# A change to a kernel

A Trainium2 kernel in raw Bass. Each change is traced through the code before it is run; then its result is given, and at the end why.

## The inputs

From the reference program:

~~~python
D_MODEL = 1024
BATCH = 1
SEQ = 1024
DEPTH = 1
DEC_BATCH = 8
DEC_SEQ = 8
PAST_LEN = 1024
PAGE_SIZE = 128
MIX_W = D_MODEL
ATTN_W = MIX_W // 2
POOL_W = MIX_W - ATTN_W
HEAD_DIM = 64
N_HEADS = ATTN_W // HEAD_DIM
N_KV_HEADS = 2
HEADS_PER_KV = N_HEADS // N_KV_HEADS
SCALE = HEAD_DIM ** -0.5
ROT_DIM = HEAD_DIM // 4
ROPE_THETA = 500000.0
CMP_LEN = 32
CMP_STRIDE = 16
CMP_HID = HEAD_DIM
SEL_BLOCK = 64
SEL_TOPN = 16
WINDOW = 512
Q_BLOCK = 128
FORCE_BONUS = 1000.0
POOL_WINDOWS = (2, 4, 8, 16)
N_POOL_GROUPS = len(POOL_WINDOWS)
POOL_CH = POOL_W // N_POOL_GROUPS
POOL_HIST = max(POOL_WINDOWS) - 1
N_MEM = 256
MEM_HEADS = 4
MEM_HEAD_DIM = 128
MEM_W = MEM_HEADS * MEM_HEAD_DIM
D_FF = 4 * D_MODEL
EPS = 1e-6
KV_W = 2 * N_KV_HEADS * HEAD_DIM
IN_SPLITS = (ATTN_W, ATTN_W + KV_W, ATTN_W + 2 * KV_W, ATTN_W + 3 * KV_W, ATTN_W + 3 * KV_W + 3 * N_HEADS)
N_IN = ATTN_W + 3 * KV_W + 3 * N_HEADS + POOL_W
kernel_name = 'nsa_pool_hybrid_decode_step'
~~~

The reference program's inputs, by name, type and shape:

~~~text
x_prompt: float32 [1, 1024, 1024]
x_sample: float32 [8, 8, 1024]
cache_cmp_kv: float32 [1, 80, 128, 2, 2, 64]
cache_sel_kv: float32 [1, 80, 128, 2, 2, 64]
cache_win_kv: float32 [1, 8, 512, 2, 2, 64]
state_pool: float32 [1, 8, 15, 512]
cache_mem_kv: float32 [1, 8, 256, 2, 4, 128]
page_table: int32 [8, 8]
mem_prompt: float32 [1, 256, 1024]
w_in: float32 [1, 1024, 1816]
pe_cmp: float32 [1, 2, 32, 64]
w_cmp1: float32 [1, 2, 2048, 64]
w_cmp2: float32 [1, 2, 64, 64]
w_pool: float32 [1, 4, 128, 128]
g_attn_out: float32 [1, 512]
pool_scale: float32 [1, 512]
w_out: float32 [1, 1024, 1024]
g_norm1: float32 [1, 1024]
g_norm2: float32 [1, 1024]
g_mem: float32 [1, 1024]
w_mq: float32 [1, 1024, 512]
w_mkv: float32 [1, 1024, 1024]
w_mo: float32 [1, 512, 1024]
g_norm3: float32 [1, 1024]
w_up: float32 [1, 1024, 4096]
w_down: float32 [1, 4096, 1024]
g_final: float32 [1024]
~~~

## The kernel

This version passes the check below. Parts that the changes do not touch are left out, as marked.

~~~python
from contextlib import ExitStack
import numpy as np
import concourse.bass as bass
from concourse import mybir
F32 = mybir.dt.float32
F32R = mybir.dt.float32r
I32 = mybir.dt.int32
ALU = mybir.AluOpType
ACT = mybir.ActivationFunctionType
AX = mybir.AxisListType
P = 128
DM = 1024
SEQ = 1024
DB, DT = 8, 8
PAST = 1024
PAGE = 128
# ... lines 17 to 26 left out
NCMP = NCH - 1
# ... lines 28 to 32 left out
EPS = 1e-6
NT = SEQ // P + 1
KC = DM // P
NEG = -1e30
TOK = SEQ + DB * DT
def rows_of(i):
    return P if i < NT - 1 else DB * DT
class Phase:
# ... lines 41 to 43 left out
    def sb(self, name, shape, dt=F32, side=None):
        return self.ctx.enter_context(self.nc.sbuf_tensor(f"{self.tag}_{name}", shape, dt, side=side))
    def ps(self, name, shape):
        return self.ctx.enter_context(self.nc.psum_tensor(f"{self.tag}_{name}", shape, F32))
    def sem(self, name):
        s = self.nc.alloc_semaphore(f"{self.tag}_{name}")
        self.sems.append(s)
        return s
# ... lines 52 to 57 left out
        self.eng, self.sem, self.n = eng, sem, 0
# ... lines 59 to 62 left out
def project(nc, tag, ident, table, t, o, yq, q_rot, x_of, ahead, s_mem, s_kv):
# ... lines 64 to 67 left out
    MEM = NMEM // P
    tiles = [0, n_s] + list(range(1, n_s))
    n = MEM + len(tiles)
    sources = [mem[i] for i in range(MEM)] + [x_of(i) for i in tiles]
    rows = [P] * MEM + [rows_of(i) for i in tiles]
# ... lines 73 to 76 left out
    RAW = 4
# ... lines 78 to 81 left out
    with ExitStack() as ctx:
        ph = Phase(nc, ctx, tag)
# ... lines 84 to 91 left out
        gT = ph.sb("gT", [P, 2, KC])
        stat = ph.sb("stat", [P, 2, n])
# ... lines 94 to 97 left out
        s_w = [ph.sem(f"weight_slot{k}_loaded") for k in range(RAW)]
# ... lines 99 to 107 left out
        s_sum = ph.sem("squares_summed")
        s_ms = ph.sem("mean_square_made")
        s_sd = ph.sem("root_taken")
        s_xn = ph.sem("x_scaled")
        s_tr = ph.sem("x_transposed")
# ... lines 113 to 161 left out
        with nc.Block() as block:
# ... lines 163 to 198 left out
            def _(act):
# ... lines 200 to 202 left out
                def square_sum(j):
# ... lines 204 to 212 left out
                    nc.scalar.activation(yq[0:r, y_of[j], 0:DM], x_t[0:r, j % 2, :], ACT.Square,
                                         accum_out=stat[0:r, 0, j:j + 1]).then_inc(s_sum, 1)
# ... lines 215 to 457 left out
def pool_branch(nc, t, ident, x_of, mT, y_new, w_raw, s_w, s_pool, p_pool, s_st, gain, s_gain):
# ... lines 459 to 463 left out
    with ExitStack() as ctx:
        ph = Phase(nc, ctx, "pool")
# ... lines 466 to 470 left out
        junk = ph.sb("junk", [P, DM])
        gT = ph.sb("gT", [P, KC])
        stat = ph.sb("stat", [P, 4, NT])
# ... lines 474 to 485 left out
        s_c = ph.sem("constants_loaded")
        s_sum = ph.sem("squares_summed")
        s_ms = ph.sem("mean_square_made")
        s_sd = ph.sem("root_taken")
        s_xn = ph.sem("x_scaled")
        s_tr = ph.sem("x_transposed")
# ... lines 492 to 515 left out
        with nc.Block() as block:
# ... lines 517 to 615 left out
            def _(act):
                act.dma_start(gT[:, :], t["g_norm1"][0].rearrange("(c p) -> p c", p=P),
                              allow_slow_non_contiguous=True).then_inc(s_g, 16)
                def square_sum(i):
# ... lines 620 to 626 left out
                    nc.scalar.activation(junk[0:r, :], x_t[0:r, i % XS, :], ACT.Square,
                                         accum_out=stat[0:r, 0, i:i + 1]).then_inc(s_sum, 1)
                    act.wait_ge(s_ms, i + 1)
                    nc.scalar.activation(stat[0:r, 2, i:i + 1], stat[0:r, 1, i:i + 1], ACT.Sqrt).then_inc(s_sd, 1)
                def hi(i):
                    r = rows_of(i)
                    for h in range(2):
                        act.wait_ge(s_tr, 2 * i + h + 1)
                        nc.scalar.copy(xT_hi[:, 4 * h:4 * h + 4, i * P:i * P + r], psT[h][:, :, 0:r]).then_inc(s_th, 1)
                def weight_hi(c):
# ... lines 637 to 639 left out
                    nc.scalar.mul(w_hi[:, c, :], slots[:, c % WS, :], gT[:, c:c + 1]).then_inc(s_hi, 1)
# ... lines 641 to 652 left out
                def write_mix(g):
                    for k, (a, b) in enumerate(cols):
                        n = 3 * groups.index(g) + k
                        act.wait_ge(s_mix, n + 1)
                        nc.scalar.copy(mT[:, g, a:b], psM[n % 2][:, 0:b - a]).then_inc(s_m, 1)
# ... lines 658 to 704 left out
            def _(dve):
                chain = Chain(dve, s_dve)
                def scale_x(i):
                    r = rows_of(i)
                    dve.wait_ge(s_sum, i + 1)
                    nc.vector.tensor_scalar(stat[0:r, 1, i:i + 1], stat[0:r, 0, i:i + 1], 1.0 / DM, EPS,
                                            ALU.mult, ALU.add).then_inc(s_ms, 1)
                    dve.wait_ge(s_sd, i + 1)
# ... lines 713 to 773 left out
                dve.wait_ge(s_c, 48)
# ... lines 775 to 777 left out
CMP_RAW = 3
N_SP = 4
class CompressInputs:
    def __init__(self, nc, ctx, t, table):
        ph = Phase(nc, ctx, "cmpin")
        self.t, self.table = t, table
        self.raw = [ph.sb(f"raw{k}", [P, 4, 2, 2 * NG, HD], side="right") for k in range(CMP_RAW - 1)]
# ... lines 785 to 787 left out
        self.s_raw = [ph.sem(f"pages_slot{k}_loaded") for k in range(CMP_RAW)]
        self.s_raw_act = [ph.sem(f"last_page_slot{k}_loaded") for k in range(CMP_RAW)]
        self.s_raw_pool = [ph.sem(f"late_pages_slot{k}_loaded") for k in range(CMP_RAW)]
        self.s_sel = [ph.sem(f"sample{b}_selected_pages_loaded") for b in range(2)]
        self.phase = ph
        self.s_c = ph.sem("weights_loaded")
        self.s_pl = ph.sem("pe_loaded")
    def load_pages(self, eng, q, pages, loaded):
        cache = self.t["cache_cmp_kv"][0].rearrange("n (p r) u g d -> n p (r u g d)", r=2)
        half = PAGE // 2
        for n in pages:
            page = eng.value_load(self.table[0:1, q * DB + n:q * DB + n + 1], min_val=0, max_val=cache.shape[0] - 1)
            dst = self.raw[q % CMP_RAW][half * (n % 2):half * (n % 2) + half, n // 2].rearrange("p r c d -> p (r c d)")
            eng.dma_start(dst, cache[bass.DynSlice(page, 1)].rearrange("a p f -> (a p) f")
                          ).then_inc(loaded[q % CMP_RAW], 16)
# ... lines 803 to 813 left out
    def load_ahead(self, eng):
        self.load_pages(eng, 0, range(PAST // PAGE), self.s_raw)
        for c in range(2):
            for r in range(2):
                src = self.t["w_cmp1"][0, c].rearrange("(r j p) h -> r p j h", r=2, p=P)[r]
                eng.dma_start(self.w1[:, c, :, r, :], src).then_inc(self.s_c, 16)
            for k in range(2):
                eng.dma_start(self.w2[:, c, k * HD:(k + 1) * HD], self.t["w_cmp2"][0, c]).then_inc(self.s_c, 16)
# ... lines 822 to 825 left out
def compress(nc, t, ident, ahead, o, ck_s, cv_s, ck_hi, ck_lo, cv_p, s_stored, n_stored):
    n_seq = DB + 1
    n_j = STRIDE // 2
    n_pages = PAST // PAGE
    RAW = CMP_RAW
    w1, w2, pe_t, s_raw, s_c, s_pl = ahead.w1, ahead.w2, ahead.pe_t, ahead.s_raw, ahead.s_c, ahead.s_pl
    batches = [range(a, min(a + 2, n_seq)) for a in range(0, n_seq, 2)]
    n_b = len(batches)
    with ExitStack() as ctx:
        ph = Phase(nc, ctx, "cmp")
        ahead.raw.append(ph.sb("raw2", [P, 4, 2, 2 * NG, HD]))
        raw = ahead.raw
        pairs = ph.sb("paired", [P, 2, 4, 2 * NG, 2, HD])
# ... lines 839 to 846 left out
        psT = [ph.ps(f"psT{k}", [P, 4, P]) for k in range(3)]
        psU = [ph.ps(f"psU{k}", [P, 2, NG, 2, NCH]) for k in range(2)]
        psV = [ph.ps(f"psV{k}", [HD, 4, 2 * HD]) for k in range(2)]
        psP = ph.ps("psP", [P, 512])
        psE = psP[0:HD, 256:258]
        out_p = psP[:, 0:256].rearrange("p (a g n) -> p a g n", a=2, g=NG)
        s_pair = ph.sem("columns_paired")
        s_first = ph.sem("first_columns_paired_by_vector")
        s_tr = ph.sem("tile_transposed")
# ... lines 856 to 872 left out
        def paired(q):
            return 4 * (q + 1) - 2
        with nc.Block() as block:
            @block.sync
            def _(sp):
                for q in range(RAW - 1, DB):
# ... lines 879 to 885 stand in the diff
                for b, q in enumerate((DB - 2, DB - 1)):
                    sp.wait_ge(s_pair, paired(q))
                    ahead.load_selected(sp, b)
            @block.gpsimd
# ... lines 890 to 901 stand in the diff
                        pool.wait_ge(ahead.s_raw_pool[q % RAW], 16 * by_pool)
                        pool.wait_ge(ahead.s_raw_act[q % RAW], 16 * by_act)
                    for k in range(4 if q else 2):
                        if q >= 2:
# ... lines 906 to 916 stand in the diff
                    for k in range(4):
                        u = 4 * q + k
                        if q == 0 and k >= 2:
                            pe.wait_ge(s_first, k - 1)
                        else:
                            pe.wait_ge(s_pair, u + 1 if q == 0 else u - 1)
                        if u >= 3:
                            pe.wait_ge(s_rl, u - 2)
                        for cg in range(2 * NG):
                            m = nc.tensor.transpose(psT[u % 3][:, cg, :], pairs[:, q % 2, k, cg].rearrange("p r d -> p (r d)"),
                                                    ident[:, :])
                        m.then_inc(s_tr, 1)
# ... lines 929 to 942 left out
                for v in range(n_b):
# ... lines 944 to 946 left out
                    if v == 1:
                        pe.wait_ge(s_c, 16 * 8)
# ... lines 949 to 973 left out
            def _(act):
                def hi(q):
                    v = q // 2
                    for k in range(4):
                        u = 4 * q + k
                        act.wait_ge(s_tr, u + 1)
# ... lines 980 to 984 left out
                def weight_hi(c):
                    act.wait_ge(s_c, 16 * 8)
                    nc.scalar.copy(w1_hi[:, c, :, :], w1[:, c, :, :, :].rearrange("p j r h -> p j (r h)")).then_inc(s_wh, 1)
                def load_last_page(q):
                    if RAW - 1 <= q < DB:
                        if q >= RAW:
                            act.wait_ge(s_pair, paired(q - RAW))
                            act.wait_ge(s_first, 2)
# ... lines 993 to 1030 left out
            def _(dve):
                chain = Chain(dve, s_dve)
                dve.wait_ge(s_raw[0], 16 * n_pages)
                for k in range(2, 4):
                    nc.vector.tensor_copy(pairs[:, 0, k], raw[0][:, k].rearrange("p r c d -> p c r d")).then_inc(s_first, 1)
# ... lines 1036 to 1107 left out
def sample_attention(nc, t, ident, table, ahead, o, yq, q_rot, ck_s, cv_s):
    R = NH * DT
# ... lines 1110 to 1113 left out
    with ExitStack() as ctx:
        ph = Phase(nc, ctx, "smp")
# ... lines 1116 to 1129 left out
        stat = ph.sb("stat", [R2, 2, 16])
# ... lines 1131 to 1138 left out
        s_c = ph.sem("constants_loaded")
# ... lines 1140 to 1203 left out
        with nc.Block() as block:
            def load_pages(eng, first, b, queue_sem):
                if b >= KV:
                    eng.wait_ge(s_o, (b - KV) // 2 + 1)
                for n in range(first, PAST // PAGE, 2):
                    page = eng.value_load(table[0:1, b * DB + n:b * DB + n + 1], min_val=0,
                                          max_val=cache.shape[0] - 1)
                    eng.dma_start(sel_of(b)[:, n, :], cache[bass.DynSlice(page, 1)].rearrange("a p f -> (a p) f")
                                  ).then_inc(queue_sem[b % KV], 16)
# ... lines 1213 to 1499 left out
def prompt_attention(nc, t, ident, yq, q_rot, ck_hi, ck_lo, cv_p, aT):
# ... lines 1501 to 1553 left out
    with ExitStack() as ctx:
        ph = Phase(nc, ctx, "att")
# ... lines 1556 to 1567 left out
        stat = ph.sb("stat", [P, 2 * HPG, 16])
# ... lines 1569 to 1582 left out
        s_c = ph.sem("constants_loaded")
# ... lines 1584 to 1620 left out
        with nc.Block() as block:
# ... lines 1622 to 1663 left out
            def _(pe):
                def product(u, arg):
# ... lines 1666 to 1669 left out
                    rows = NCMP if branch == 2 else P
# ... lines 1671 to 1682 left out
                rows = sample_rows(yq)
# ... lines 1684 to 1759 left out
            def _(act):
                act.wait_ge(s_c, 16)
                nc.scalar.copy(identR[:, :], ident[:, :]).then_inc(s_mr, 1)
# ... lines 1763 to 1766 left out
                for kind, arg in steps():
# ... lines 1768 to 1779 left out
                    elif kind == "sel exp":
# ... lines 1781 to 1786 left out
                        nc.scalar.activation(prob[:, slot, 0:nsel], flatA[:, a0:a0 + nsel], ACT.Exp, bias=stat[:, slot, 1:2],
                                             accum_out=stat[:, slot, 5:6]).then_inc(s_ea, 1)
                    elif kind == "win exp":
# ... lines 1790 to 1797 left out
                        nc.scalar.activation(prob[:, slot, P_CMP0:P_COLS], flatB[:, b1:b1 + NCH], ACT.Exp,
                                             bias=stat[:, slot, 0:1], accum_out=stat[:, slot, 4:5]).then_inc(s_eb, 1)
# ... lines 1800 to 1814 left out
            def _(dve):
# ... lines 1816 to 1824 left out
                nc.vector.reciprocal(flat_gate, flat_gate).then_inc(s_g, 1)
                dve.wait_ge(s_g, 1)
                for kind, arg in steps():
# ... lines 1828 to 1865 left out
                    elif kind == "scale":
# ... lines 1867 to 1873 left out
                        chain(nc.vector.reciprocal(st[:, 8:11], st[:, 4:7]))
# ... lines 1875 to 1887 left out
                    elif kind == "drain":
                        u = arg[0]
                        i, g = units[u]
                        dve.wait_ge(s_oc, u + 1)
                        halves = psO[:, :, :].rearrange("p (m e) t -> p e m t", e=2)
# ... lines 1893 to 1899 stand in the diff
        w_lo = ph.sb("w_lo", [P, KC, DM], F32R)
        ones = ph.sb("ones", [P, 1])
        sq = ph.sb("sq", [P, 2, KC, P])
        both = ph.sb("both", [P, 2, 2, P])
        low = ph.sb("low", [DB * DT, 2, 2, 512])
        mixg = ph.sb("mixg", [P, KC, P])
        m_hi = ph.sb("m_hi", [P, 2, KC, P], F32R)
# ... lines 1907 to 1912 stand in the diff
        s_one = ph.sem("ones_written")
        s_x = ph.sem("x_loaded")
        s_sq = ph.sem("squares_made")
        s_pair = ph.sem("square_slices_paired")
# ... lines 1917 to 1919 left out
        s_ms = ph.sem("mean_squares_made")
        s_sd = ph.sem("roots_taken")
        s_mg = ph.sem("gain_applied")
        s_mh = ph.sem("mix_hi_made")
# ... lines 1924 to 1929 stand in the diff
        def rows(j):
            return rows_of(tiles[j])
        def cols(j):
            return slice(tiles[j] * P, tiles[j] * P + rows(j))
        with nc.Block() as block:
            @block.sync
            def _(sp):
                for j in range(NT):
                    sp.dma_start(x[0:rows(j), tiles[j], :], x_of(tiles[j])).then_inc(s_x, 16)
                flat = raw[:, :, :].rearrange("p c n -> p (c n)")
                sp.wait_ge(s_hi, KC // 2)
                sp.wait_ge(s_lo, KC // 2)
                sp.dma_start(flat[:, 0:KC * AW].rearrange("p (c n) -> p c n", c=KC),
                             t["w_mq"][0].rearrange("(c p) n -> p c n", p=P)).then_inc(s_next[0], 16)
                sp.wait_ge(s_hi, KC)
                sp.wait_ge(s_lo, KC)
                sp.dma_start(flat[:, KC * AW:2 * KC * AW].rearrange("p (c n) -> p c n", c=MH),
                             t["w_mo"][0].rearrange("(c p) n -> p c n", p=P)).then_inc(s_next[1], 16)
                sp.wait_ge(s_pool_stored, 16 * (DB + 2))
# ... lines 1949 to 1954 stand in the diff
                    parts = sq[:, j % 2, :, 0:r].rearrange("p (k e f) t -> p k e f t", k=2, e=2)
                    nc.gpsimd.tensor_tensor(parts[:, :, 0], parts[:, :, 0], parts[:, :, 1], ALU.add).then_inc(s_pair, 1)
                    pool.wait_ge(s_pair, j + 1)
                    if j >= 2:
                        pool.wait_ge(s_n, j - 1)
                    nc.gpsimd.tensor_tensor(both[:, j % 2, :, 0:r], parts[:, :, 0, 0], parts[:, :, 0, 1],
                                            ALU.add).then_inc(s_both, 1)
            @block.tensor
            def _(pe):
                def sums(j):
                    r = rows(j)
                    pe.wait_ge(s_both, j + 1)
                    if j >= 2:
                        pe.wait_ge(s_ms, j - 1)
# ... lines 1969 to 1972 left out
                for j in range(NT):
                    r = rows(j)
# ... lines 1975 to 1982 left out
                    for h, c in order:
                        if j and c == 0:
                            pe.wait_ge(s_y, 2 * (j - 1) + h + 1)
# ... lines 1986 to 2009 left out
            def _(act):
                def squares(j):
                    r = rows(j)
                    if j >= 2:
                        act.wait_ge(s_both, j - 1)
                    nc.scalar.activation(sq[:, j % 2, 0:4, 0:r], aT[:, :, cols(j)], ACT.Square)
                    nc.scalar.activation(sq[:, j % 2, 4:8, 0:r], mT[:, :, cols(j)], ACT.Square).then_inc(s_sq, 1)
                def hi(j):
                    r = rows(j)
                    act.wait_ge(s_mg, j + 1)
# ... lines 2020 to 2025 stand in the diff
                    if c == 0:
                        hi(0)
                    if c == 2:
                        squares(0)
                for j in range(NT):
                    r = rows(j)
# ... lines 2032 to 2034 left out
                    act.wait_ge(s_ms, j + 1)
                    nc.scalar.activation(stat[0:r, j, 2:4], stat[0:r, j, 0:2], ACT.Sqrt).then_inc(s_sd, 1)
                    if j == SAMPLE:
                        for h in range(2):
                            act.wait_ge(s_mm, 2 * j + h + 1)
# ... lines 2040 to 2045 stand in the diff
                def gains(j):
                    r = rows(j)
                    if j:
                        dve.wait_ge(s_ml, j)
                    for k, src in enumerate((aT, mT)):
                        g = gT[:, 4 * k:4 * k + 4].unsqueeze(2).broadcast_to([P, 4, r])
                        m = nc.vector.tensor_tensor(mixg[:, 4 * k:4 * k + 4, 0:r], src[:, :, cols(j)], g, ALU.mult)
                    m.then_inc(s_mg, 1)
                def lo(j):
                    r = rows(j)
# ... lines 2056 to 2059 left out
                dve.wait_ge(s_c, 32)
                gains(0)
                for c in range(KC):
# ... lines 2063 to 2065 left out
                    nc.vector.tensor_tensor(w_lo[:, c, :], raw[:, c, :], w_hi[:, c, :].bitcast(F32),
                                            ALU.subtract).then_inc(s_lo, 1)
                dve.wait_ge(s_x, 16 * NT)
                for j in range(NT):
                    r = rows(j)
                    if j + 1 < NT:
                        gains(j + 1)
                        lo(j + 1)
                    dve.wait_ge(s_n, j + 1)
                    nc.vector.tensor_scalar(stat[0:r, j, 0:2], psN[j % 2][0:r, :], 1.0 / AW, EPS, ALU.mult,
# ... lines 2076 to 2081 stand in the diff
                            dve.wait_ge(s_low, h + 1)
                            for k in range(2):
                                chain(nc.vector.scalar_tensor_tensor(xh, low[:, h, k, :], stat[0:r, j, 4 + k:5 + k], xh,
                                                                     ALU.mult, ALU.add))
                        dve.wait_ge(s_mm, 2 * j + h + 1)
                        chain(nc.vector.scalar_tensor_tensor(xh, acc[0][h][0:r, :], stat[0:r, j, 4:5], xh, ALU.mult,
                                                             ALU.add))
                        nc.vector.scalar_tensor_tensor(xh, acc[1][h][0:r, :], stat[0:r, j, 5:6], xh, ALU.mult,
                                                       ALU.add).then_inc(s_y, 1)
class MlpInputs:
    FIRST = 3
    def __init__(self, nc, shared, stat):
        self.g_3 = shared[:, 0:DM]
        self.junk = shared[:, DM:2 * DM]
# ... lines 2096 to 2102 stand in the diff
    R = MH * DT
    MEM = 2
    r_s = DB * DT
    n_prompt = NT - 1
    tiles = [i_s] + list(range(n_prompt))
    with ExitStack() as ctx:
        ph = Phase(nc, ctx, "cross")
        wq_hi = ph.sb("wq_hi", [P, KC, AW], F32R)
        wq_lo = ph.sb("wq_lo", [P, KC, AW], F32R)
        wo_hi = ph.sb("wo_hi", [P, MH, DM], F32R)
        wo_lo = ph.sb("wo_lo", [P, MH, DM], F32R)
        gT = ph.sb("gT", [P, KC])
# ... lines 2115 to 2121 stand in the diff
        mem_p = shared[:, 4 * DM:6 * DM].rearrange("p (k n) -> p k n", k=n_kb)
        kT_hi = ph.sb("kT_hi", [P, n_kb, MH, P], F32R)
        kT_lo = ph.sb("kT_lo", [P, n_kb, MH, P], F32R)
        qm = ph.sb("qm", [P, AW])
# ... lines 2126 to 2135 left out
        psT = [ph.ps(f"psT{k}", [P, 4, P]) for k in range(2)]
        psQ = ph.ps("psQ", [P, 512])
        psS = ph.ps("psS", [P, MH, NMEM])
        psO = ph.ps("psO", [P, 4, P])
        psY = ph.ps("psY", [P, 512])
        psH = ph.ps("psH", [P, 512])
# ... lines 2142 to 2150 left out
        s_sum = ph.sem("squares_summed")
        s_ms = ph.sem("mean_square_made")
        s_sd = ph.sem("root_taken")
        s_xn = ph.sem("x_scaled")
        s_tr = ph.sem("x_transposed")
# ... lines 2156 to 2171 left out
        s_y = ph.sem("products_made")
# ... lines 2173 to 2192 left out
        with nc.Block() as block:
            @block.sync
            def _(sp):
# ... lines 2196 to 2207 left out
                sp.dma_start(mlp_in.g_3, t["g_norm3"].broadcast_to([P, DM])).then_inc(mlp_in.s_g, 16)
# ... lines 2209 to 2212 left out
            def _(pe):
                def x_transposes(p):
# ... lines 2215 to 2220 left out
                    for c in range(KC):
                        m = nc.tensor.transpose(psT[c // 4][:, c % 4, 0:r], xs[0:r, c * P:(c + 1) * P], ident[0:r, 0:r])
                        if c % 4 == 3:
                            m.then_inc(s_tr, 1)
# ... lines 2225 to 2268 left out
                def back(j, half):
# ... lines 2270 to 2279 left out
                    m.then_inc(s_y, 1)
# ... lines 2281 to 2310 left out
                for kb in range(n_kb):
                    for h in range(MH):
                        m = nc.tensor.transpose(psT[kb][:, h, :], mem_p[:, kb, h * MD:(h + 1) * MD], ident[:, :])
# ... lines 2314 to 2345 left out
            def _(act):
                def norm(p):
                    i = tiles[p]
                    r = rows_of(i)
                    if p:
# ... lines 2351 to 2357 stand in the diff
                    for h in range(2):
                        act.wait_ge(s_tr, 2 * p + h + 1)
                        if p:
                            act.wait_ge(s_q, p)
                        nc.scalar.copy(xT_hi[:, 4 * h:4 * h + 4, 0:r], psT[h][:, :, 0:r]).then_inc(s_th, 1)
                def q_copy(p):
                    r = rows_of(tiles[p])
# ... lines 2365 to 2373 left out
                def weight_hi(c):
                    src, whi, _ = weights[c]
                    act.wait_ge(s_raw[c // KC], 16)
                    if c < KC:
                        act.wait_ge(s_g, 16)
                        nc.scalar.mul(whi, src, gT[:, c:c + 1]).then_inc(s_hi, 1)
                    else:
                        nc.scalar.copy(whi, src).then_inc(s_hi, 1)
                def o_hi(j, r, src):
# ... lines 2383 to 2393 stand in the diff
                    nc.scalar.copy(kT_hi[:, kb], psT[kb][:, :, :]).then_inc(s_mh, 1)
                x_hi(1)
# ... lines 2396 to 2402 stand in the diff
                    act.wait_ge(s_m, j + 1)
                    for h in range(MH):
                        nc.scalar.activation(prob[:, h, :], psS[:, h, :], ACT.Exp, bias=sm[:, j % 2, 1, h:h + 1],
                                             scale=scale, accum_out=sm[:, j % 2, 2, h:h + 1]).then_inc(s_e, 1)
# ... lines 2407 to 2413 stand in the diff
                    for kb in range(n_kb):
                        act.wait_ge(s_pt, n_kb * j + kb + 1)
                        nc.scalar.copy(pT[:, kb], psT[kb][:, :, :]).then_inc(s_pc, 1)
# ... lines 2417 to 2424 left out
                    nc.scalar.activation(prob_s[:, :], psH[0:R, 0:NMEM], ACT.Exp, bias=sm_s[:, j % 2, 1:2],
                                         scale=scale, accum_out=sm_s[:, j % 2, 2:3]).then_inc(s_se, 1)
                    if j + 3 < NT:
                        x_hi(j + 3)
                def first_squares(i):
# ... lines 2430 to 2432 left out
                    nc.scalar.activation(mlp_in.junk, x[:, i, :], ACT.Square,
                                         accum_out=mlp_in.stat[:, 0, i, 0:1]).then_inc(s_fs, 1)
# ... lines 2435 to 2443 left out
                nc.scalar.activation(mlp_in.stat[:, 0, 0:mlp_in.FIRST, 2], mlp_in.stat[:, 0, 0:mlp_in.FIRST, 1], ACT.Sqrt
                                     ).then_inc(s_fr, 1)
            @block.vector
            def _(dve):
                chain = Chain(dve, s_dve)
# ... lines 2449 to 2459 stand in the diff
                    for h in range(2):
                        dve.wait_ge(s_th, 2 * p + h + 1)
                        nc.vector.tensor_tensor(xT_lo[:, 4 * h:4 * h + 4, 0:r], psT[h][:, :, 0:r],
                                                xT_hi[:, 4 * h:4 * h + 4, 0:r].bitcast(F32), ALU.subtract).then_inc(s_tl, 1)
# ... lines 2464 to 2467 left out
                def add_y(j, half):
                    r = rows_of(j)
                    dve.wait_ge(s_y, 2 * j + half + 1)
                    xh = x[0:r, j, 512 * half:512 * half + 512]
                    nc.vector.tensor_tensor(xh, psY[0:r, :], xh, ALU.add).then_inc(s_x, 1)
                def weight_lo(c):
                    src, whi, wlo = weights[c]
                    dve.wait_ge(s_hi, c + 1)
                    if c < KC:
                        nc.vector.scalar_tensor_tensor(wlo, src, gT[:, c:c + 1], whi.bitcast(F32), ALU.mult,
# ... lines 2478 to 2488 left out
                def sample_scale(b):
                    st = sm_s[:, b % 2]
                    dve.wait_ge(s_se, b + 1)
                    chain(nc.vector.reciprocal(st[:, 3:4], st[:, 2:3]))
                    nc.vector.tensor_scalar(prob_s[:, :], prob_s[:, :], st[:, 3:4], None, ALU.mult).then_inc(s_sp, 1)
                norm(0)
# ... lines 2495 to 2498 left out
                norm(1)
# ... lines 2500 to 2539 left out
                dve.wait_ge(s_fs, mlp_in.FIRST)
                first = mlp_in.stat[:, 0, 0:mlp_in.FIRST]
                nc.vector.tensor_scalar(first[:, :, 1], first[:, :, 0], 1.0 / DM, EPS, ALU.mult, ALU.add).then_inc(s_fm, 1)
# ... lines 2543 to 2545 left out
                dve.wait_ge(mlp_in.s_g, 16)
# ... lines 2547 to 2561 left out
def mlp(nc, t, ident, x, y_of, s_st, up_raw, dn_raw, s_r, mlp_in):
# ... lines 2563 to 2568 left out
    with ExitStack() as ctx:
        ph = Phase(nc, ctx, "mlp")
        g_3, xs, junk, stat = mlp_in.g_3, mlp_in.xs, mlp_in.junk, mlp_in.stat
# ... lines 2572 to 2590 left out
        s_sum = ph.sem("squares_summed")
        s_ms = ph.sem("mean_square_made")
        s_sd = ph.sem("root_taken")
        s_xn = ph.sem("x_scaled")
        s_tr = ph.sem("half_tile_transposed")
# ... lines 2596 to 2605 left out
        s_y = ph.sem("y_ready")
# ... lines 2607 to 2612 left out
        def rows(i):
            return rows_of(order[i])
# ... lines 2615 to 2664 left out
        with nc.Block() as block:
            @block.sync
            def _(sp):
# ... lines 2668 to 2683 left out
                sp.wait_ge(s_y, n_y + 1)
                sp.dma_start(y_of(b), x[:, b, :]).then_inc(s_sl, 16)
                for h in range(2):
                    sp.wait_ge(s_y, n_y + 2 + h)
# ... lines 2688 to 2690 left out
            def _(pool):
# ... lines 2692 to 2694 left out
                for i in range(groups[LAST][0]):
                    pool.wait_ge(s_y, i + 1)
                    pool.dma_start(y_of(order[i]), x[0:rows(i), order[i], :]).then_inc(s_st, 16)
# ... lines 2698 to 2769 left out
            def _(act):
                n_s = n_t = 0
                def norm(which, i):
                    r = rows(i)
                    if n_s:
                        act.wait_ge(s_sum, n_s)
                    nc.scalar.activation(junk[0:r, :], x[0:r, order[i], :], ACT.Square,
                                         accum_out=stat[0:r, which, order[i], 0:1]).then_inc(s_sum, 1)
                    act.wait_ge(s_ms, n_s + 1)
                    nc.scalar.activation(stat[0:r, which, order[i], 2:3], stat[0:r, which, order[i], 1:2], ACT.Sqrt).then_inc(s_sd, 1)
# ... lines 2780 to 2808 left out
                for kind, arg, n in plan:
# ... lines 2810 to 2839 left out
                    elif kind == "tail":
                        def last_square(i):
                            act.wait_ge(s_acc, 2 * (i + 1))
                            act.wait_ge(s_sum, n_s + i - groups[LAST][0])
                            nc.scalar.activation(junk[:, :], x[:, order[i], :], ACT.Square,
                                                 accum_out=stat[:, 1, order[i], 0:1]).then_inc(s_sum, 1)
                        def last_root(i):
                            act.wait_ge(s_ms, n_s + i - groups[LAST][0] + 1)
                            nc.scalar.activation(stat[:, 1, order[i], 2:3], stat[:, 1, order[i], 1:2], ACT.Sqrt).then_inc(s_sd, 1)
# ... lines 2849 to 2856 left out
            def _(dve):
                chain = Chain(dve, s_dve)
                n_s = n_t = 0
                def rms(which, i):
                    r = rows(i)
                    st = stat[0:r, which, order[i]]
                    dve.wait_ge(s_sum, n_s + 1)
                    nc.vector.tensor_scalar(st[:, 1:2], st[:, 0:1], 1.0 / DM, EPS, ALU.mult, ALU.add).then_inc(s_ms, 1)
                    dve.wait_ge(s_sd, n_s + 1)
# ... lines 2866 to 2898 left out
                for kind, arg, n in plan:
                    if kind == "norm":
# ... lines 2901 to 2908 left out
                        dve.wait_ge(s_tr, 2 * (i - 1))
# ... lines 2910 to 2927 left out
                    elif kind == "end":
                        g = arg[0]
                        for k, i in enumerate(groups[g]):
                            r = rows(i)
                            for half in range(2):
# ... lines 2933 to 2938 left out
                                nc.vector.tensor_tensor(xh, acc[k][half][0:r, :], xh, ALU.add).then_inc(s_acc, 1)
                    elif kind == "tail":
                        def last_add(k):
                            i = groups[LAST][k]
                            dve.wait_ge(s_tile, k + 1)
                            for half in range(2):
                                xh = x[:, order[i], 512 * half:512 * half + 512]
                                nc.vector.tensor_tensor(xh, acc[k][half][:, :], xh, ALU.add).then_inc(s_acc, 1)
                        def last_mean(k):
                            st = stat[:, 1, order[groups[LAST][k]]]
                            dve.wait_ge(s_sum, n_s + k + 1)
                            nc.vector.tensor_scalar(st[:, 1:2], st[:, 0:1], 1.0 / DM, EPS, ALU.mult, ALU.add).then_inc(s_ms, 1)
                        def last_factor(k):
                            st = stat[:, 1, order[groups[LAST][k]]]
                            dve.wait_ge(s_sd, n_s + k + 1)
                            nc.vector.reciprocal(st[:, 3:4], st[:, 2:3]).then_inc(s_f, 1)
                        def last_scale(k, c0, c1):
                            i = order[groups[LAST][k]]
                            dve.wait_ge(s_f, k + 1)
                            nc.vector.scalar_tensor_tensor(x[:, i, c0:c1], x[:, i, c0:c1], stat[:, 1, i, 3:4], g_last[:, c0:c1],
                                                           ALU.mult, ALU.mult).then_inc(s_y, 1)
# ... lines 2960 to 2971 left out
                    else:
# ... lines 2973 to 2977 left out
                        nc.vector.scalar_tensor_tensor(x[0:r, order[i], :], x[0:r, order[i], :], f, g_last[0:r, :], ALU.mult,
                                                       ALU.mult).then_inc(s_y, 1)
# ... lines 2980 to 3023 left out
def build(nc, t, o):
    with ExitStack() as ctx:
        top = Phase(nc, ctx, "top")
        stored = [nc.alloc_semaphore(f"{tag}_outputs_stored") for tag in ("memory", "poolin", "qkv", "mlp")]
        x_p = t["x_prompt"].rearrange("a (i p) d -> (a i) p d", p=P)
        x_s = t["x_sample"].rearrange("b t d -> (b t) d")
        ident = top.sb("ident", [P, P])
        table = top.sb("table", [1, DB * DB], I32)
        def x_of(i):
            return x_p[i] if i < NT - 1 else x_s
        mix_scope = top.ctx.enter_context(ExitStack())
        mixed = Phase(nc, mix_scope, "mixed")
        yq_scope = top.ctx.enter_context(ExitStack())
# ... lines 3037 to 3039 left out
        ahead_scope = top.ctx.enter_context(ExitStack())
        cmp_in = CompressInputs(nc, ahead_scope, t, table)
        n_kv_stores = project(nc, "qkv", ident, table, t, o, yq, q_rot, x_of, cmp_in.load_ahead, stored[0], stored[2])
        with ExitStack() as c3:
# ... lines 3044 to 3047 left out
            with ExitStack() as c4:
# ... lines 3049 to 3051 left out
                compress(nc, t, ident, cmp_in, o, ck_s, cv_s, ck_hi, ck_lo, cv_p, stored[2], n_kv_stores)
                sample_attention(nc, t, ident, table, cmp_in, o, yq, q_rot, ck_s, cv_s)
                ahead_scope.close()
            aT = mixed.sb("aT", [P, 4, TOK], side="right")
            prompt_attention(nc, t, ident, yq, q_rot, ck_hi, ck_lo, cv_p, aT)
        yq_scope.close()
        mT = mixed.sb("mT", [P, 4, TOK], side="right")
        w_out_raw = top.sb("w_out_raw", [P, KC, DM])
        s_cross_w = [nc.alloc_semaphore(f"cross_{name}_weights_loaded") for name in ("q", "output")]
        s_mlp_w = [nc.alloc_semaphore(f"mlp_raw_loaded_{name}") for name in ("even", "odd")]
        s_w_out = [mixed.sem(f"w_out_slice{c}_loaded") for c in range(KC)]
        gain = mixed.sb("gain", [P, KC], side="right")
        s_gain = mixed.sem("gains_loaded")
# ... lines 3065 to 3071 stand in the diff
        mlp_in = MlpInputs(nc, shared, top.sb("mlp_stat", [P, 2, NT, 4]))
# ... lines 3073 to 3079 stand in the diff
def kernel(**inputs):
    import concourse.bacc as _bacc
    from concourse.bass_utils import run_bass_kernel_spmd as _run
    nc = _bacc.Bacc("TRN2", target_bir_lowering=False, num_devices=1)
# ... lines 3084 to 3091 left out
~~~

## The check

Each version is built for the chip and then run in the instruction-level simulator with its race detector on. The run must end, and the outputs must be finite and agree with the reference within bounds. A version can fail by a data race, a semaphore race, a deadlock, NaN or inf, wrong values, a read of memory that it has not written, or a refusal by the build. The simulator fills memory that was never written with NaN and refuses most reads of bytes that still belong to an earlier tile.

## Change 1, to the kernel above

~~~diff
--- before.py
+++ after.py
@@ -879,7 +879,7 @@
                     if q >= RAW:
                         sp.wait_ge(s_pair, paired(q - RAW))
                         sp.wait_ge(s_first, 2)
-                    ahead.load_pages(sp, q, range(N_SP), s_raw)
+                    ahead.load_pages(sp, q, range(N_SP if q >= RAW else n_pages - 1), s_raw)
                 sp.wait_ge(s_pair, paired(DB - RAW))
                 sp.wait_ge(s_stored, 16 * n_stored)
                 sp.dma_start(raw[DB % RAW][:, :, :, :, :].rearrange("p k r c d -> p k (r c d)"), own).then_inc(s_raw[DB % RAW], 16)
@@ -890,12 +890,10 @@
             def _(pool):
                 n = PAST // PAGE
                 for q in range(n_seq):
-                    if q == 1:
-                        ahead.load_pages(pool, RAW - 1, range(N_SP, n - 1), ahead.s_raw_pool)
                     by_sp, by_pool, by_act = 0, 0, 0
                     for s in range(q % RAW, q + 1, RAW):
-                        by_sp += 1 if s == DB else n if s < RAW - 1 else N_SP
-                        by_pool += 0 if s == DB or s < RAW - 1 else n - 1 - N_SP
+                        by_sp += 1 if s == DB else n if s < RAW - 1 else n - 1 if s == RAW - 1 else N_SP
+                        by_pool += 0 if s == DB or s < RAW else n - 1 - N_SP
                         by_act += 0 if s == DB or s < RAW - 1 else 1
                     pool.wait_ge(s_raw[q % RAW], 16 * by_sp)
                     if by_pool:
@@ -906,11 +904,10 @@
                             pool.wait_ge(s_tr, 4 * (q - 2) + k + 1)
                         nc.gpsimd.tensor_copy(pairs[:, q % 2, k], raw[q % RAW][:, k].rearrange("p r c d -> p c r d")
                                               ).then_inc(s_pair, 1)
-                    if q + RAW < DB:
-                        pool.wait_ge(s_pair, paired(q))
-                        if q == 0:
-                            pool.wait_ge(s_first, 2)
-                        ahead.load_pages(pool, q + RAW, range(N_SP, n - 1), ahead.s_raw_pool)
+                    if 1 <= q and q - 1 + RAW < DB:
+                        pool.wait_ge(s_pair, paired(q - 1))
+                        pool.wait_ge(s_first, 2)
+                        ahead.load_pages(pool, q - 1 + RAW, range(N_SP, n - 1), ahead.s_raw_pool)
             @block.tensor
             def _(pe):
                 def transposes(q):
@@ -1893,7 +1890,7 @@
                         dst = aT[:, 2 * g:2 * g + 2, i * P:(i + 1) * P]
                         nc.vector.tensor_tensor(dst[0:HD], halves[0:HD, 0], other[0:HD], ALU.add)
                         nc.vector.tensor_tensor(dst[HD:P], halves[HD:P, 1], other[HD:P], ALU.add).then_inc(s_od, 1)
-def mix_out(nc, t, x_of, aT, mT, x, raw, s_w, gT, s_c, s_next, s_pool_stored):
+def mix_out(nc, t, x_of, aT, mT, x, raw, s_w, gT, s_c, s_next, s_pool_stored, nstat):
     with ExitStack() as ctx:
         ph = Phase(nc, ctx, "out")
         w_hi = ph.sb("w_hi", [P, KC, DM], F32R)
@@ -1907,6 +1904,7 @@
         m_lo = ph.sb("m_lo", [P, 2, KC, P], F32R)
         stat = ph.sb("stat", [P, NT, 6])
         acc = [[ph.ps(f"acc{k}{h}", [P, 512]) for h in range(2)] for k in range(2)]
+        junk = ph.ps("junk", [P, DM])
         psN = [ph.ps(f"psN{k}", [P, 2]) for k in range(2)]
         s_hi = ph.sem("weight_hi_made")
         s_lo = ph.sem("weight_lo_made")
@@ -1924,6 +1922,10 @@
         s_ml = ph.sem("mix_lo_made")
         s_mm = ph.sem("half_multiplied")
         s_y = ph.sem("half_added")
+        s_ns = ph.sem("output_squares_summed")
+        s_nz = ph.sem("output_sums_preset")
+        s_nm = ph.sem("output_mean_squares_made")
+        s_nr = ph.sem("output_roots_taken")
         s_dve = ph.sem("vector_chain")
         tiles = [0, NT - 1] + list(range(1, NT - 1))
         SAMPLE = 1
@@ -1949,6 +1951,7 @@
             @block.gpsimd
             def _(pool):
                 nc.gpsimd.memset(ones[:, :], 1.0).then_inc(s_one, 1)
+                nc.gpsimd.memset(nstat[:, :, 0:1], 1.0).then_inc(s_nz, 1)
                 for j in range(NT):
                     r = rows(j)
                     pool.wait_ge(s_sq, j + 1)
@@ -2020,6 +2023,14 @@
                     if j >= 2:
                         act.wait_ge(s_mm, 2 * (j - 1))
                     nc.scalar.copy(m_hi[:, j % 2, :, 0:r], mixg[:, :, 0:r]).then_inc(s_mh, 1)
+                def output_sum(j):
+                    r = rows(j)
+                    act.wait_ge(s_y, 2 * (j + 1))
+                    act.wait_ge(s_nz, 1)
+                    if j:
+                        act.wait_ge(s_ns, j)
+                    nc.scalar.activation(junk[0:r, :], x[0:r, tiles[j], :], ACT.Square,
+                                         accum_out=nstat[0:r, tiles[j], 0:1]).then_inc(s_ns, 1)
                 for c in range(KC):
                     act.wait_ge(s_w[c], 16)
                     nc.scalar.copy(w_hi[:, c, :], raw[:, c, :]).then_inc(s_hi, 1)
@@ -2040,6 +2051,10 @@
                             for k in range(2):
                                 m = nc.scalar.copy(low[:, h, k, :], acc[k][h][r:2 * r, :])
                             m.then_inc(s_low, 1)
+                    if j:
+                        output_sum(j - 1)
+                act.wait_ge(s_nm, 1)
+                nc.scalar.activation(nstat[:, :, 2:3], nstat[:, :, 1:2], ACT.Sqrt).then_inc(s_nr, 1)
             @block.vector
             def _(dve):
                 chain = Chain(dve, s_dve)
@@ -2076,6 +2091,12 @@
                                             ALU.add).then_inc(s_ms, 1)
                     dve.wait_ge(s_sd, j + 1)
                     chain(nc.vector.reciprocal(stat[0:r, j, 4:6], stat[0:r, j, 2:4]))
+                    if j == NT - 1:
+                        dve.wait_ge(s_ns, NT - 1)
+                        nc.vector.tensor_scalar(nstat[:, :, 1:2], nstat[:, :, 0:1], 1.0 / DM, EPS, ALU.mult, ALU.add
+                                                ).then_inc(s_nm, 1)
+                        dve.wait_ge(s_nr, 1)
+                        chain(nc.vector.reciprocal(nstat[:, :, 3:4], nstat[:, :, 2:3]))
                     for h in range(2):
                         xh = x[0:r, tiles[j], 512 * h:512 * h + 512]
                         if j == SAMPLE:
@@ -2096,7 +2117,7 @@
         self.xs = shared[:, 4 * DM:6 * DM].rearrange("p (k n) -> p k n", k=2)
         self.stat = stat
         self.s_g = nc.alloc_semaphore("mlp_gain_loaded")
-def cross_attention(nc, t, ident, o, x, raw, s_raw, mlp_loads, shared, mlp_in):
+def cross_attention(nc, t, ident, o, x, raw, s_raw, mlp_loads, shared, mlp_in, stat):
     scale = MD ** -0.5
     n_kb = NMEM // P
     i_s = NT - 1
@@ -2115,7 +2136,6 @@
         xs = ph.sb("xs", [P, DM])
         xT_hi = ph.sb("xT_hi", [P, KC, P], F32R)
         xT_lo = ph.sb("xT_lo", [P, KC, P], F32R)
-        stat = ph.sb("stat", [P, NT, 4])
         sm = ph.sb("sm", [P, 2, 4, MH])
         sm_s = ph.sb("sm_s", [R, 2, 4])
         mem = shared[:, 0:4 * DM].rearrange("p (m k n) -> p m k n", m=MEM, k=n_kb)
@@ -2351,7 +2371,7 @@
                         act.wait_ge(s_tr, 2 * p)
                     nc.scalar.activation(xs[0:r, :], x[0:r, i, :], ACT.Square,
                                          accum_out=stat[0:r, i, 0:1]).then_inc(s_sum, 1)
-                    act.wait_ge(s_ms, p + 1)
+                    act.wait_ge(s_ms, 1)
                     nc.scalar.activation(stat[0:r, i, 2:3], stat[0:r, i, 1:2], ACT.Sqrt).then_inc(s_sd, 1)
                 def x_hi(p):
                     r = rows_of(tiles[p])
@@ -2383,11 +2403,9 @@
                     if j:
                         act.wait_ge(s_y, 2 * j)
                     nc.scalar.copy(oT_hi[:, :, 0:r], src).then_inc(s_oh, 1)
-                norm(0)
                 x_hi(0)
                 for c in range(KC):
                     weight_hi(c)
-                norm(1)
                 q_copy(0)
                 for kb in range(n_kb):
                     act.wait_ge(s_mt, kb + 1)
@@ -2396,7 +2414,6 @@
                 for c in range(KC, len(weights)):
                     weight_hi(c)
                 q_copy(1)
-                norm(2)
                 q_hi(1)
                 x_hi(2)
                 for j in range(n_prompt):
@@ -2407,7 +2424,7 @@
                     for kb in range(n_kb):
                         act.wait_ge(s_kt, n_kb * j + kb + 1)
                         nc.scalar.copy(kT_s[:, kb], psT[kb][:, :, :]).then_inc(s_kc, 1)
-                    if j + 3 < NT:
+                    if j + 3 == NT - 1:
                         norm(j + 3)
                     if j + 2 < NT:
                         q_copy(j + 2)
@@ -2449,11 +2466,14 @@
                 def norm(p):
                     i = tiles[p]
                     r = rows_of(i)
-                    dve.wait_ge(s_sum, p + 1)
-                    nc.vector.tensor_scalar(stat[0:r, i, 1:2], stat[0:r, i, 0:1], 1.0 / DM, EPS, ALU.mult,
-                                            ALU.add).then_inc(s_ms, 1)
-                    dve.wait_ge(s_sd, p + 1)
-                    chain(nc.vector.reciprocal(stat[0:r, i, 3:4], stat[0:r, i, 2:3]))
+                    if p:
+                        dve.wait_ge(s_tr, 2 * p)
+                    if p == NT - 1:
+                        dve.wait_ge(s_sum, 1)
+                        nc.vector.tensor_scalar(stat[0:r, i, 1:2], stat[0:r, i, 0:1], 1.0 / DM, EPS, ALU.mult,
+                                                ALU.add).then_inc(s_ms, 1)
+                        dve.wait_ge(s_sd, 1)
+                        chain(nc.vector.reciprocal(stat[0:r, i, 3:4], stat[0:r, i, 2:3]))
                     nc.vector.tensor_scalar(xs[0:r, :], x[0:r, i, :], stat[0:r, i, 3:4], None, ALU.mult).then_inc(s_xn, 1)
                 def x_lo(p):
                     r = rows_of(tiles[p])
@@ -3065,7 +3085,8 @@
         y_new = mixed.sb("y_new", [HIST + DB * DT, PW], side="right")
         pool_branch(nc, t, ident, x_of, mT, y_new, w_out_raw, s_w_out, o["s_pool"][0], o["p_pool"][0, 0], stored[1], gain, s_gain)
         x = top.sb("x", [P, NT, DM])
-        mix_out(nc, t, x_of, aT, mT, x, w_out_raw, s_w_out, gain, s_gain, s_cross_w, stored[1])
+        nstat = top.sb("cross_stat", [P, NT, 4])
+        mix_out(nc, t, x_of, aT, mT, x, w_out_raw, s_w_out, gain, s_gain, s_cross_w, stored[1], nstat)
         mix_scope.close()
         up_raw, dn_raw = mlp_raw(w_out_raw)
         shared = top.sb("shared", [P, 6 * DM])
@@ -3073,7 +3094,7 @@
         def first_mlp_loads(eng):
             for k in range(2):
                 mlp_load(eng, t, up_raw, dn_raw, s_mlp_w, 0, k)
-        cross_attention(nc, t, ident, o, x, w_out_raw, s_cross_w, first_mlp_loads, shared, mlp_in)
+        cross_attention(nc, t, ident, o, x, w_out_raw, s_cross_w, first_mlp_loads, shared, mlp_in, nstat)
         y_p = o["y_prompt"].rearrange("a (i p) d -> (a i) p d", p=P)
         y_s = o["y_sample"].rearrange("b t d -> (b t) d")
         mlp(nc, t, ident, x, lambda i: y_p[i] if i < NT - 1 else y_s, stored[3], up_raw, dn_raw, s_mlp_w, mlp_in)
~~~

### Trace

1. The diff, in order.
- SP loader in `compress`: for q=2 SP now loads `range(7)` into `raw[2]` on `s_raw[2]`; for q>=3 it still loads 4 pages.
- Pool body: the load of sequence 2 at `q == 1` is gone; the `by_sp` and `by_pool` counts change; `by_act` does not.
- Pool tail: the late-page load moves one iteration later, to `q - 1 + RAW`.
- `mix_out`: new argument `nstat`, PSUM `junk` [128,1024], semaphores `s_ns`, `s_nz`, `s_nm`, `s_nr`; a Pool memset; ACT `output_sum` and a root; DVE mean and reciprocal at j=8.
- `cross_attention`: `stat` becomes an argument; ACT `norm` runs only at p=8; DVE `norm` waits on `s_tr` and computes statistics only at p=8.
- `build`: `nstat` in top, [128,9,4], 144 B per partition.

2. Page counts with RAW=3, n=8, N_SP=4. `s_raw[2]` receives 7 (q=2), 4 (q=5) and 1 (the `own` load). `by_sp` gives q=2: 7; q=5: 7+4=11; q=8: 12. These agree. Slot 0 gives q=0: 8, q=3: 12, q=6: 16; the new branch does not touch it. `s_raw_pool[2]` now receives only q=5's 3 pages, and `by_pool` gives q=2: 0, q=5: 3, q=8: 3. These agree as well.

3. Pool's late loads. At q=1 it waits `paired(0)`=2 and `s_first` 2, then loads pages 4 to 6 of sequence 3 into slot 0. At q=5 it waits `paired(4)` and loads sequence 7. The guard `q - 1 + RAW < DB` stops there. Sequence 3 is needed at iteration 3 and its load is issued at iteration 1, so Pool does not wait on a load that stands behind the wait. This closes.

4. Page 7 of sequence 2: which wait covers it? SP's `range(n_pages - 1)` stops at page 6. ACT's `load_last_page(q)` has the guard `if RAW - 1 <= q < DB`, which admits q=2, and `by_act` counts 1 for s=2. The consumer's waits are:
`if by_pool:`
`pool.wait_ge(ahead.s_raw_pool[q % RAW], 16 * by_pool)`
`pool.wait_ge(ahead.s_raw_act[q % RAW], 16 * by_act)`
Both waits are indented under `if by_pool`. Before the change q=2 had `by_pool`=3, so both were issued. Now `by_pool`=0 at q=2, so the wait for `s_raw_act[2]` >= 16 is skipped although `by_act`=1.

5. Is that order supplied elsewhere? At q=2, k=3, Pool's `tensor_copy` reads `raw[2][:, 3]`, all 128 partitions. Page 7 goes to `half * (7 % 2)` = 64, so partitions 64 to 127 of index `7 // 2` = 3: the same bytes. Pool's remaining waits are `s_raw[2]` >= 112, raised by SP's seven DMAs, and `s_tr` >= k+1, raised by PE on sequence 0. Neither counts ACT's DMA. The Trainium skill's DMA page says different DMAs are not ordered with one another and that only the full completion semaphore shows that data has landed. Issuing the ACT load early therefore does not order it. No printed line other than the skipped one waits on `s_raw_act`, though parts of ACT's body are left out.

6. Later slots. q=3: `by_pool`=3, so the ACT wait is issued with `by_act`=1. q=5: it waits 32 on `s_raw_act[2]`, which then also covers sequence 2's page, too late for the q=2 read. q=0 and q=1 have `by_act`=0. Only q=2 is bare.

7. `mix_out` PSUM. `acc` is 4 tensors of 2048 B, 4 banks; `junk` is 4096 B, 2 banks; the two `psN` fit in the remaining 2 banks even at one each. Eight in all. ACT writes fp32 to PSUM, which is allowed. Successive `junk` writes are separated by `act.wait_ge(s_ns, j)`.

8. SBUF during `mix_out`. Phase tensors: 32768+32768+4+8192+2048+8192+4096+8192+8192+216=104668. Top: 512+256+32768+36864+144=70544. Right side: `aT` and `mT` 17408 each, `gain` 32, `y_new` 2048 (512 pool channels in fp32), 36896. The sum is 212108 B against about 208 KiB (about 212,800 B), so about 700 B remain. The skill gives 208 KiB only approximately, but the growth is 144 B. In `cross_attention` the tensor merely moves. The `mlp` total cannot be formed.

9. Could the new waits in `mix_out` deadlock? ACT at iteration j runs `output_sum(j - 1)` after `s_ms` >= j+1. DVE raises that in its iteration j, after issuing the adds that bring `s_y` to 2j, so the wait on `s_y` adds no cycle. At j=1 the `low` copies precede it, so DVE's `s_low` wait is fed. At j=8 DVE raises `s_ms`, gets `s_sd` 9, then waits `s_ns` 8; ACT's `output_sum(7)` needs `s_y` 16, from j=7. Then `s_nm` feeds ACT's root and `s_nr` feeds DVE. No cycle.

10. First writers of `nstat`. Pool presets column 0 to 1.0 for all nine tiles. ACT waits `s_nz` before writing sums, so DVE's whole-column read after `s_ns` 8 is ordered behind the memset too. The sample tile's rows 64 to 127 and tile 7 hold 1.0, and all roots are finite. The order [0,8,1..7] leaves only tile 7 without a sum.

11. `cross_attention`. Its order is [8,0..7], so p=8 is tile 7, exactly the missing one. ACT runs `norm` at j=5 only, raising `s_sum` and `s_sd` once; the waits on 1 match. ACT's scratch write to `xs` waits `s_tr` 16, past the transposes of p=7; DVE waits `s_tr` 2p before each overwrite and, at p=8, `s_sum` 1. This replaces the order that ACT's removed `norm` calls gave.

12. Weighing. The normalisation move closes in its waits, PSUM and first writes. The page redistribution removes a needed wait: Pool's read of `raw[2]` at q=2 is unordered with ACT's DMA of page 7. The DMA may well land early in simulated time, so wrong or unwritten data is only possible; the missing order holds on every schedule. The forecast is a data race report in `compress`.

Verdict before the run: it fails with a data race (chance of passing: 4 in 100).

### Result

The version failed with a data race.

~~~text
RaceCondition: Single-core race (core 0)
READ(cmp_raw2) without proper synchronization with prior op WRITE(cmp_raw2) that updates cmpin_last_page_slot2_loaded to 16, but this READ only waited on cmpin_last_page_slot2_loaded >= 0. The prior op is SDMA packets on HWDGE queue of Activation (qActDynamicHW) engines 0,1,2,3,4,5,6,7,8,9,10,11,12,13,14,15 (#2 on engine 0).
Prior Instruction I-3309 : ACT DMACopy out=[dt.float32@cmp_raw2_set+132608:[[2048, 64], [1, 512]], R64[Activation_bcreg0_lo:Activation_bcreg0_hi]] in=[dt.float32@in_cache_cmp_kv_set:R[Activation_tmp_3307][[512, 64], [1, 512]], R64[Activation_bcreg0_lo:Activation_bcreg0_hi]] queue=qActDynamicHW mode=Copy oob_is_err=True cce_op=AluOpType.bypass single_packet=False ant_dge_precooked=False  update:S[cmpin_last_page_slot2_loaded]+=16
Current Instruction I-2529 :  PL TensorCopy wait:S[cmp_tile_transposed]>=4 out=[dt.float32@cmp_paired_set+1536:[[4096, 128], [1, 512]]] in=[dt.float32@cmp_raw2_set+1536:[[2048, 128], [64, 4], [256, 2], [1, 64]]]  update:S[cmp_columns_paired]++1
~~~

## Trying a fix

Step 4 found it: the read of `cmp_raw2` at +1536 is Pool's copy q=2, k=3, and the write at 132608 = 64*2048+1536 is page 7. `by_pool`=0 skips the `s_raw_act[2]` wait of 16. That wait needs its own guard, `by_act`; no other printed wait is nested so.

~~~diff
--- before.py
+++ after.py
@@ -899,4 +899,5 @@
                     if by_pool:
                         pool.wait_ge(ahead.s_raw_pool[q % RAW], 16 * by_pool)
+                    if by_act:
                         pool.wait_ge(ahead.s_raw_act[q % RAW], 16 * by_act)
                     for k in range(4 if q else 2):
~~~

At q=2 Pool now waits for 16 on `s_raw_act[2]` before any copy. ACT's load of page 7 needs nothing from Pool there, since its printed waits apply only from q=3, so no cycle is likely. Sequence 5's increment follows `paired(2)` and cannot race. No memory is added. The remaining risk is a hidden fault in the moved normalisation, whose `s_tr`, `s_sum` and `s_ns` waits close on the printed lines. Chance of passing: 86 in 100.

The patched version passed the check.

The pass confirms that the skipped wait was the only fault the check finds in this version; it was not run on a chip. The patch cures the fault: Pool's wait for ACT's page has its own guard. It gives up nothing of the change, and at every other iteration the emitted waits are as before. Where ACT calls `load_last_page(2)` is left out, so the printed lines alone do not rule out a cycle; the pass shows that the run ends.

## Why change 1 failed

The deciding rule comes from the Trainium skill's DMA page: a DMA's data is known to have landed only once its completion semaphore has reached the full count, so a reader that nothing else orders after that DMA needs a wait for that count. In the passing kernel `by_pool` was 3 at q=2, so the guard `if by_pool:` happened to emit the wait for ACT's page too. A chip could read stale bytes in page 7 as well; not run on one.

The trace in hindsight. The forecast before the first run was right, by the right cause. Steps 4 and 5 decided it and hold. Recounted: 7, 11 and 12 on `s_raw[2]`; 32 on `s_raw_act[2]` at q=5; 212108 B in `mix_out`, leaving about 700.

Step 4 inferred ACT's load of page 7 from a guard whose DMA line is left out; I-3309 shows that write. The patched version's pass settles for the check the doubts on space, PSUM, deadlock and the moved statistics in steps 7 to 11, since the patch leaves those lines as they were.

To carry over. When a change moves loads between queues so that one queue's count becomes zero for some iteration, check every wait nested under that count's guard. A wait for another queue's DMA needs a guard that holds whenever that queue's own count is above zero, unless other waits already order the reader after that DMA.
